# Forward pass of a hybrid S5, attention, retention and LRU layer stack

A Trainium2 kernel in raw Bass, and a series of changes to it. Each change is traced through the code, then its result is given.

The kernel runs 256 tokens of width 2048 through an S5 mixer with a GLU, two gated feed-forward blocks, a dilated attention block and two layers that mix retention, differential attention and a linear recurrence. Every weight matrix in `plan` is streamed by the sync engine in chunks into the eight slots of `raw`; ScalarE makes the rounded part `whi`, VectorE the remainder `wlo`, and TensorE accumulates three products per chunk in PSUM panels of 512 columns. Working buffers are placed by hand with `at(kb, ...)`, so buffers of different phases share the same SBUF bytes. Ordering between engines is by explicit semaphores: `raw_ready`, `hi_done`, `lo_done` and `chunk_used` pace the weight stream, `evac_done` paces the PSUM panels, and the `Links` helper makes an engine wait for its own earlier instruction.

## The inputs

The reference program's inputs, by name, type and shape:

~~~text
x: float32 [1, 256, 2048]
mix_norm: float32 [2, 2048]
ffn_norm: float32 [2, 2048]
ssm_a_re: float32 [1, 128, 64]
ssm_a_im: float32 [1, 128, 64]
ssm_log_dt: float32 [1, 128]
ssm_b_re: float32 [1, 128, 64, 16]
ssm_b_im: float32 [1, 128, 64, 16]
ssm_c_re: float32 [1, 128, 16, 64]
ssm_c_im: float32 [1, 128, 16, 64]
ssm_d: float32 [1, 2048]
w_glu: float32 [1, 2048, 4096]
kv_norm: float32 [2048]
w_kv: float32 [2048, 4096]
k_norm: float32 [128]
w_q: float32 [1, 2048, 6144]
q_norm: float32 [1, 3, 128]
w_o: float32 [1, 2048, 2048]
w_gate_up: float32 [2, 2048, 11264]
w_down: float32 [2, 5632, 2048]
positions_2: int32 [1, 256]
pre_norm_g_2: float32 [2, 2048]
w_in_2: float32 [2, 2048, 6656]
diff_lambda_q1_2: float32 [2, 64]
diff_lambda_k1_2: float32 [2, 64]
diff_lambda_q2_2: float32 [2, 64]
diff_lambda_k2_2: float32 [2, 64]
diff_subln_g_2: float32 [2, 128]
lru_conv_w_2: float32 [2, 4, 768]
lru_conv_b_2: float32 [2, 768]
lru_wa_2: float32 [2, 8, 96, 96]
lru_ba_2: float32 [2, 768]
lru_wx_2: float32 [2, 8, 96, 96]
lru_bx_2: float32 [2, 768]
lru_lambda_2: float32 [2, 768]
w_out_2: float32 [2, 2048, 2048]
post_norm_g_2: float32 [2, 2048]
~~~

## The kernel

This version passes the check below. Parts that the changes do not touch are left out, as marked.

~~~python
import math
from contextlib import ExitStack
import numpy as np
import concourse.bass as bass
from concourse import mybir
F32 = mybir.dt.float32
F32R = mybir.dt.float32r
BF16 = mybir.dt.bfloat16
I32 = mybir.dt.int32
ALU = mybir.AluOpType
ACT = mybir.ActivationFunctionType
AX = mybir.AxisListType
P = 128
T = 256
TB = T // P
D = 2048
KT = D // P
DFF = 5632
EPS = 1e-6
PANEL = 512
CK = 2
RAW = 8
AHEAD = 6
SPLIT = 2
HEADS, DH = 16, 128
NG = 3
RH, DIFH = 6, 4
RW, DW, LW = RH * DH, DIFH * DH, 768
LB, LBW = 8, 96
DIN = 4 * RW + 4 * DW + 2 * LW
C_RQ, C_RK, C_RV, C_RG = 0, RW, 2 * RW, 3 * RW
C_DQ, C_DK, C_DV, C_DG = 4 * RW, 4 * RW + DW, 4 * RW + 2 * DW, 4 * RW + 3 * DW
C_LX, C_LG = 4 * RW + 4 * DW, 4 * RW + 4 * DW + LW
NLAYER2 = 2
BIG = 1.0e30
MAGIC = 12582912.0
TWO_PI_BELOW = 6.2831850
C1 = 6.28125
C2 = float(np.float32(round((2 * math.pi - C1) * 2**21) / 2**21))
C3 = 2 * math.pi - C1 - C2
KB = 1024
class Gemm:
    def __init__(self, name, w, chunks, panels, cols, chunk0, panel0, slot_uses):
        self.name, self.w, self.chunks, self.panels, self.cols = name, w, chunks, panels, cols
        self.chunk0, self.panel0, self.slot_uses = chunk0, panel0, list(slot_uses)
        self.first = int(name == "glu")
        self.per = [chunks // RAW + (s < chunks % RAW) for s in range(RAW)]
    def chunk(self, q, k):
        return q * self.chunks + (self.chunk0 + k)
    def raw_count(self, q, k):
        s = k % RAW
        return q * (16 * self.per[s]) + 16 * (self.slot_uses[s] + k // RAW + 1)
    def done(self, q):
        return (q + 1) * self.chunks + (self.chunk0 + SPLIT)
    def evacuated(self, q):
        return q + (self.panel0 + 3)
    @property
    def all_evacuated(self):
        return self.panel0 + self.panels + 2
def plan(w):
    plain = lambda i, j: i * (2 * PANEL) + j * PANEL
    table = [
        ("glu", w["w_glu"][0], D, 8, lambda i, j: i * PANEL + ((1 - j) * D - PANEL)),
        ("gu0", w["w_gate_up"][0], D, 22, lambda i, j: i * PANEL + j * DFF),
        ("dn0", w["w_down"][0], DFF, 4, plain),
        ("k", w["w_kv"], D, 4, plain),
        ("v", w["w_kv"], D, 4, lambda i, j: i * (2 * PANEL) + (j * PANEL + D)),
        ("q", w["w_q"][0], D, 12, plain),
        ("o", w["w_o"][0], D, 4, plain),
        ("gu1", w["w_gate_up"][1], D, 22, lambda i, j: i * PANEL + j * DFF),
        ("dn1", w["w_down"][1], DFF, 4, plain),
    ]
    for l in range(NLAYER2):
        table += [(f"in{l}", w["w_in_2"][l], D, 13, plain), (f"out{l}", w["w_out_2"][l], D, 4, plain)]
    gemms, chunk0, panel0, uses = {}, 0, 0, [0] * RAW
    for name, ap, k, panels, cols in table:
        g = Gemm(name, ap, k // (P * CK), panels, cols, chunk0, panel0, uses)
        gemms[name] = g
        chunk0 += g.chunks * panels
        panel0 += panels
        uses = [u + n * panels for u, n in zip(uses, g.per)]
    return gemms
def heads_in_turn(eng, a, b, last=None):
# ... lines 84 to 86 left out
    b(0, 0)
    with eng.Fori(0, HEADS // 2 - 1) as n:
        for j in range(2):
            a(n * 2 + (j + 2), j)
# ... lines 91 to 96 left out
    def __init__(self, eng, sem):
        self.eng, self.sem, self.n = eng, sem, 0
    def link(self, instruction):
        self.n += 1
        instruction.then_inc(self.sem, 1)
        self.eng.wait_ge(self.sem, self.n)
GAINS = ["mix0", "ffn0", "kv", "mix1", "ffn1", "pre0", "pre1", "skip"]
TURNS = ["mix0", "ffn0", "kv", "mix1", "ffn1", "pre0", None, "pre1", None]
T_MIX0, T_FFN0, T_KV, T_MIX1, T_FFN1 = range(5)
T_PRE, T_OUT = (5, 7), (6, 8)
N_MIX0, N_FFN0, N_KV, N_FFN1 = range(4)
N_PRE = (4, 5)
def program(nc, w, c, out):
    G = plan(w)
    with ExitStack() as ctx:
        def sb(name, shape, dt=F32):
            return ctx.enter_context(nc.sbuf_tensor(name, shape, dt))
        def sem(name):
            return ctx.enter_context(nc.semaphore(name))
# ... lines 116 to 126 left out
        ps = ctx.enter_context(nc.psum_tensor("ps", [P, 8, 512], F32))
        def at(kb, name, shape, dt=F32):
            with ExitStack() as scope:
                if kb:
                    scope.enter_context(nc.sbuf_tensor(f"before_{name}", [P, int(kb * KB // 4)], F32))
                return scope.enter_context(nc.sbuf_tensor(name, shape, dt))
# ... lines 133 to 151 left out
        hd_sd = sem("hd_sd")
        nrm_ssq, nrm_ms, nrm_sd, xn_ready = sem("nrm_ssq"), sem("nrm_ms"), sem("nrm_sd"), sem("xn_ready")
        tr_ready, tr_hi, tr_lo = sem("tr_ready"), sem("tr_hi"), sem("tr_lo")
        head_link, s5_link = sem("head_link"), sem("s5_link")
# ... lines 156 to 170 left out
        tval = at(100, "s5_tval", [P, T])
        us = at(101, "s5_us", [P, T])
        bx = at(102, "s5_bx", [P, 2, 4, 2, 16])
        cx = at(103, "s5_cx", [P, 2, 2, 64])
        bt = at(104, "s5_bt", [P, 2, P])
        ct3 = at(105, "s5_ct3", [P, 3, P])
        b_re = at(107, "s5_b_re", [P, 64, 16])
        b_im = at(111, "s5_b_im", [P, 64, 16])
        par = at(115, "s5_par", [P, 20, 64])
        a_rows = at(121, "s5_a_rows", [P, P])
        dt_rows = at(121.5, "s5_dt_rows", [64, 2])
        dt_wide = at(122, "s5_dt_wide", [64, 2, 64])
        parity = at(122.5, "s5_parity", [P, 4])
        gain_rows = at(123, "gain_rows", [P, P])
        absf = at(124, "s5_absf", [P, 4, T])
        s5_in = sem("s5_in")
        s5_a_tr, s5_dt_wide, s5_dt_tr = sem("s5_a_tr"), sem("s5_dt_wide"), sem("s5_dt_tr")
        s5_log, s5_exp = sem("s5_log"), sem("s5_exp")
        s5_par = sem("s5_par")
        s5_stage = sem("s5_stage")
        s5_tr = sem("s5_tr")
        s5_bt, s5_ct = sem("s5_bt"), sem("s5_ct")
        s5_b = sem("s5_b")
        s5_rot = sem("s5_rot")
        s5_turn, s5_whole, s5_frac = sem("s5_turn"), sem("s5_whole"), sem("s5_frac")
# ... lines 196 to 199 left out
        s5_g, s5_gh, s5_gl = sem("s5_g"), sem("s5_gh"), sem("s5_gl")
        qT = at(40, "qT", [P, NG * HEADS, T])
        kT = at(88, "kT", [P, HEADS, T])
        vt = at(104, "v_tok", [P, TB, HEADS * DH])
        dist = at(120, "dist", [P, NG * 128 + NG * 256])
        qst = at(124.5, "q_stage", [P, 2, NG, T])
        score = at(130.5, "score", [P, 2, 1152])
        wsum = at(32, "wsum", [P, 2, 384])
        wT = at(35, "wT", [P, 384])
        vst = at(36.5, "v_stage", [P, 2, TB, DH])
        slope = at(139.5, "slope", [P, HEADS, NG])
        at_small = at(139.75, "at_small", [P, 16])
        negm, den, rden = at_small[:, 0:4], at_small[:, 4:8], at_small[:, 8:12]
        qkg = at(140.25, "qk_gain", [P, 4])
        gqk = at(140.5, "gqk", [P, NG])
        hssq = at(139.875, "hssq", [P, 3, TB, 4])
        at_in, gqk_ready = sem("at_in"), sem("gqk_ready")
        at_stage, at_sc, at_bias, at_max = sem("at_stage"), sem("at_sc"), sem("at_bias"), sem("at_max")
        at_exp, at_w, at_pt, at_wt = sem("at_exp"), sem("at_w"), sem("at_pt"), sem("at_wt")
        at_pv, at_oh, at_o = sem("at_pv"), sem("at_oh"), sem("at_o")
        rope_a = at(0, "rope_a", [P, 4, 768])
        rT = at(12, "ret_T", [P, 2 * RH, T])
        dT = at(24, "dif_T", [P, 2 * DIFH, T])
        sq2 = at(0, "sq2", [P, TB, RW + DW])
        dw = at(32, "dif_w", [P, 384])
        dwT = at(33.5, "dif_wT", [P, 384])
        sub_g = at(141, "sub_g", [P, DH])
        lam_v = at(141.5, "lam_v", [P, 4, 64])
        lam_p = at(140, "lam_p", [P, 2, 64])
        proj = at(56, "proj", [P, TB, DIN])
        post_g = at(56, "post_g", [P, D])
        decay = at(108, "decay", [P, RH, 384])
        rope_cs = at(117, "rope_cs", [P, 2, TB, 96])
        rope_t = at(118.5, "rope_t", [P, 4, TB, 96])
        pos_i = at(121.5, "pos_i", [P, TB], I32)
        inv = at(121.75, "inv_freq", [P, 96])
        causal = at(122.25, "causal", [P, 384])
        m2 = at(123.75, "m2_small", [P, 64])
        ra = at(124, "ret_a", [P, 2, 384])
        ds = at(127, "dif_s", [P, 2, 2, 384])
        lru_x = at(0, "lru_x", [LBW, LB, T + 3])
        lru_c = at(8.25, "lru_c", [LBW, LB, T])
# ... lines 242 to 264 left out
        l_ht, mix_done = sem("l_ht"), sem("mix_done")
        y_ssq, y_ms, y_sd, res_added = sem("y_ssq"), sem("y_ms"), sem("y_sd"), sem("res_added")
        block = ctx.enter_context(nc.Block())
        def panel_ps(j):
            return ps[:, 2 * j:2 * j + 2, :]
        def x_written(v):
            return [(x_in, 16), (glu_added, 4), (evac_done, G["dn0"].all_evacuated),
                    (evac_done, G["o"].all_evacuated), (evac_done, G["dn1"].all_evacuated),
                    (res_added, 2)][v]
        @block.sync
        def _(sp):
            sp.dma_start(x[:], w["x"][0].rearrange("(b p) d -> p b d", p=P)).then_inc(x_in, 16)
            sp.dma_start(ident[:], c["ident"]).then_inc(ident_in, 16)
            rows = [w["mix_norm"][0], w["ffn_norm"][0], w["kv_norm"], w["mix_norm"][1], w["ffn_norm"][1],
                    w["pre_norm_g_2"][0], w["pre_norm_g_2"][1], w["ssm_d"][0]]
            for n, row in enumerate(rows):
                sp.dma_start(gain_rows[KT * n:KT * n + KT, :], row.rearrange("(k p) -> k p", p=P)).then_inc(par_in, 16)
            def load(g, q, col):
                for k in range(g.chunks):
                    sp.wait_ge(lo_done, g.chunk(q, k) + 1)
                    sp.dma_start(raw[:, k % RAW], g.w[k * CK * P:(k + 1) * CK * P, bass.ds(col, PANEL)]
                                 .rearrange("(t p) n -> p t n", p=P)).then_inc(raw_ready[k % RAW], 16)
            for g in G.values():
                with sp.Fori(g.first, g.panels // 2 + g.first) as i:
                    for j in range(2):
                        load(g, i * 2 + (j - 2 * g.first), g.cols(i, j))
                if g.panels % 2:
                    load(g, g.panels - 1, g.cols(g.panels // 2, 0))
            sp.wait_ge(res_added, 2 * NLAYER2)
            sp.dma_start(out[0].rearrange("(b p) d -> p b d", p=P), x[:]).then_inc(out_done, 16)
            sp.wait_ge(out_done, 16)
        @block.gpsimd
        def _(pool):
            pl = Links(pool, pool_link)
            pool.nop().then_inc(s5_frac, 1)
            pl.link(pool.memset(half_pi[:], math.pi / 2))
            pool.nop().then_inc(const_ready, 1)
            state_major = lambda a: a[0].rearrange("(j g) p h -> (g p) j h", g=2)
            pool.dma_start(a_rows[0:64, :], w["ssm_a_re"][0].rearrange("(j g) p -> j (g p)", g=2)).then_inc(s5_in, 16)
            pool.dma_start(a_rows[64:128, :], w["ssm_a_im"][0].rearrange("(j g) p -> j (g p)", g=2)).then_inc(s5_in, 16)
            pool.dma_start(dt_rows[:], w["ssm_log_dt"][0].rearrange("(j g) -> j g", g=2)).then_inc(s5_in, 16)
            pool.dma_start(tval[:], c["tval"]).then_inc(s5_in, 16)
            pool.dma_start(parity[:], c["parity"]).then_inc(s5_in, 16)
            pool.dma_start(b_re[:], state_major(w["ssm_b_re"])).then_inc(s5_in, 16)
            pool.dma_start(b_im[:], state_major(w["ssm_b_im"])).then_inc(s5_in, 16)
            pool.dma_start(c_re[:], w["ssm_c_re"][0].rearrange("g h p -> (g h) p")
                           .rearrange("(k q) p -> q k p", q=P)).then_inc(s5_in, 16)
            pool.dma_start(c_im[:], w["ssm_c_im"][0].rearrange("g h p -> (g h) p")
                           .rearrange("(k q) p -> q k p", q=P)).then_inc(s5_in, 16)
            pool.wait_ge(s5_in, 16 * 9)
            pool.wait_ge(s5_par, 2)
            pool.wait_ge(tr_hi, 8)
            def s5_stages(i, par_i):
                pool.wait_ge(s5_cs, i + 1)
                pool.tensor_tensor(turn[:, par_i], par[:, 8, bass.ds(i * 4, 4)].unsqueeze(2).to_broadcast([P, 4, T]),
                                   tval[:].unsqueeze(1).to_broadcast([P, 4, T]), ALU.mult).then_inc(s5_turn, 1)
                pool.wait_ge(s5_tr, i + 1)
                for n, b in enumerate((bb_re, bb_im)):
                    pool.tensor_tensor(bx[:, n], b[:, bass.ds(i * 4, 4), :].unsqueeze(2).to_broadcast([P, 4, 2, 16]),
                                       parity[:, 2:4].unsqueeze(1).unsqueeze(3).to_broadcast([P, 4, 2, 16]), ALU.mult)
                for n, cc in enumerate((c_re, c_im)):
                    pool.tensor_tensor(cx[:, n], cc[:, bass.ds(i, 1), :].to_broadcast([P, 2, 64]),
                                       parity[:, 0:2].unsqueeze(2).to_broadcast([P, 2, 64]), ALU.mult)
                pool.wait_ge(s5_b, i + 1)
                pool.tensor_copy(us[:], uT[:, bass.ds(i, 1), :].rearrange("p a t -> p (a t)")).then_inc(s5_stage, 1)
                pool.wait_ge(s5_whole, i + 1)
                pool.tensor_tensor(turn[:, par_i], turn[:, par_i], whole[:], ALU.subtract).then_inc(s5_frac, 1)
            with pool.Fori(0, KT // 2) as n:
                for j in range(2):
                    s5_stages(n * 2 + j, j)
            pool.wait_ge(x_done, 2 * 11 + 2)
            pool.wait_ge(evac_done, G["dn0"].all_evacuated)
            pool.dma_start(dist[:], c["dist"]).then_inc(at_in, 16)
            pool.dma_start(slope[:], c["slope"]).then_inc(at_in, 16)
            pool.dma_start(qkg[:, 0:NG], w["q_norm"][0].rearrange("g e -> e g"),
                           ).then_inc(at_in, 16)
            pool.dma_start(qkg[:, NG:NG + 1], w["k_norm"].rearrange("(e a) -> e a", a=1)).then_inc(at_in, 16)
            pool.wait_ge(gqk_ready, 1)
            pool.wait_ge(x_done, 2 * 27 + 2)
            pool.wait_ge(evac_done, G["q"].all_evacuated)
            def at_stages(h, j):
                pool.wait_ge(at_pv, h + 1)
                pool.tensor_tensor(qst[:, j], qT[:].rearrange("p (g h) t -> p g h t", g=NG)[:, :, bass.ds(h, 1), :]
                                   .rearrange("p g a t -> p g (a t)"),
                                   gqk[:].unsqueeze(2).to_broadcast([P, NG, T]), ALU.mult)
                pool.tensor_copy(vst[:, j], vt[:, :, bass.ds(h * DH, DH)]).then_inc(at_stage, 1)
            with pool.Fori(0, HEADS // 2) as n:
                for j in range(2):
                    at_stages(n * 2 + j, j)
# ... lines 354 to 357 left out
            for l in range(NLAYER2):
                if l:
                    pool.wait_ge(mix_done, 4 * l)
                for n, name in enumerate(("q1", "k1", "q2", "k2")):
                    pool.dma_start(lam_v[:, n, :], w[f"diff_lambda_{name}_2"][l].partition_broadcast(P)).then_inc(b2l_in, 16)
                pool.dma_start(sub_g[:], w["diff_subln_g_2"][l].partition_broadcast(P)).then_inc(b2l_in, 16)
                pool.dma_start(lru_rows[0:32, :], w["lru_conv_w_2"][l].rearrange("a (n p) -> (a n) p", p=LBW)).then_inc(lru_in, 16)
                for n, name in enumerate(("conv_b", "ba", "bx", "lambda")):
# ... lines 366 to 373 left out
        def _(act):
            al = Links(act, act_link)
            def split(g, q, ks):
                for k in ks:
                    act.wait_ge(raw_ready[k % RAW], g.raw_count(q, k))
                    act.wait_ge(chunk_used, g.chunk(q, k) + 1)
                    act.activation(whi[:, k % SPLIT], raw[:, k % RAW], ACT.Copy).then_inc(hi_done, 1)
            def whole_panel(g, q):
                act.wait_ge(chunk_used, g.done(q))
            def gate(g, q, j, func):
                whole_panel(g, q)
                act.wait_ge(evac_done, g.evacuated(q) - 1)
                act.activation(gbuf[:], panel_ps(j), func).then_inc(evac_done, 1)
            def store(g, q, j, dst):
                whole_panel(g, q)
                act.activation(dst, panel_ps(j), ACT.Copy).then_inc(evac_done, 1)
            def raw_heads(g, q, j, n):
                whole_panel(g, q)
                act.wait_ge(head_norm, n + 1)
                act.activation(gbuf[:], panel_ps(j), ACT.Copy).then_inc(evac_done, 1)
            def head_sd(n):
                act.wait_ge(hd_ms, n + 1)
                act.activation(hssq[:, 1], hssq[:, 0], ACT.Sqrt).then_inc(hd_sd, 1)
            def hidden_hi(xi, i):
                for u in range(2):
                    act.wait_ge(x_tr, xi * 2 + (u + 3))
                    act.activation(hh[:, bass.ds(i * 4 + 2 * u, 2), :],
                                   ps[:, 4 + u, :].rearrange("p (a t) -> p a t", a=2), ACT.Copy).then_inc(x_hi_done, 1)
            def heads_T(xi, dst, h0):
                for u in range(2):
                    act.wait_ge(x_tr, xi * 2 + (u + 3))
                    act.activation(dst[:, bass.ds(h0 + 2 * u, 2), :],
                                   ps[:, 4 + u, :].rearrange("p (a t) -> p a t", a=2), ACT.Copy).then_inc(x_done, 1)
            def panels(g, evac, after=None):
                def one(q, j, first=False):
                    split(g, q, range(2))
                    if not first:
                        evac(q - 1, 1 - j)
                    split(g, q, range(2, g.chunks))
                    if after and not first:
                        after(q - 1, 1 - j)
                one(0, 0, True)
                one(1, 1)
                pairs = g.panels // 2
                if pairs > 2:
                    with act.Fori(1, pairs) as i:
                        for j in range(2):
                            one(i * 2 + j, j)
                elif pairs == 2:
                    for j in range(2):
                        one(2 + j, j)
                last = 2 * pairs - 1
                if g.panels % 2:
                    one(g.panels - 1, 0)
                    last = g.panels - 1
                evac(last, last % 2)
                if after:
                    after(last, last % 2)
            def norm(v):
                act.wait_ge(*x_written(v))
                for b in range(TB):
                    if b:
                        act.wait_ge(nrm_ssq, 2 * v + b)
                    act.activation(junk[:], x[:, b, :], ACT.Square, accum_out=ssq[:, b:b + 1]).then_inc(nrm_ssq, 1)
                act.wait_ge(nrm_ms, v + 1)
                act.activation(sdev[:], msq[:], ACT.Sqrt).then_inc(nrm_sd, 1)
            def turn_hi(v):
                gain = TURNS[v]
                for u in range(8):
                    act.wait_ge(tr_ready, 8 * v + u + 1)
                    for kk in range(2):
                        kt = 2 * u + kk
                        src = ps[:, 4 + u % 4, kk * T:(kk + 1) * T]
                        dst = uT[:, kt, :] if v == T_MIX0 else xh[:, kt, :]
                        scale = 1.0 if gain is None else gains[:, GAINS.index(gain), kt:kt + 1]
                        last = act.activation(dst, src, ACT.Copy, scale=scale)
                    last.then_inc(tr_hi, 1)
# ... lines 451 to 460 left out
            al.link(act.activation(par[:, 9, :], par[:, 8, :], ACT.Abs))
            act.activation(par[:, 11, :], par[:, 9, :], ACT.Sin, bias=half_pi[:], scale=-TWO_PI_BELOW).then_inc(s5_exp, 1)
            def s5_trig(i, j):
                act.wait_ge(s5_frac, i + 2)
                act.wait_ge(s5_q, i + 1)
                act.activation(cs[:, j, 1], turn[:, j], ACT.Sin, scale=TWO_PI_BELOW)
                act.activation(absf[:], turn[:, j], ACT.Abs).then_inc(act_link, 1)
                act.wait_ge(act_link, i + 2)
                act.activation(cs[:, j, 0], absf[:], ACT.Sin, bias=half_pi[:], scale=-TWO_PI_BELOW).then_inc(s5_cs, 1)
            def s5_mats(i):
                act.wait_ge(s5_tr, i + 2)
                act.wait_ge(s5_b, i + 1)
                act.activation(bt[:], ps[:, 4, 0:2 * P].rearrange("p (a t) -> p a t", a=2), ACT.Copy).then_inc(s5_bt, 1)
                act.wait_ge(s5_y, i + 1)
                act.activation(ct3[:, 0, :], ps[:, 4, 2 * P:3 * P], ACT.Copy)
                act.activation(ct3[:, 1:3, :], ps[:, 4, 2 * P:4 * P].rearrange("p (a t) -> p a t", a=2),
                               ACT.Copy, scale=-1.0).then_inc(s5_ct, 1)
# ... lines 478 to 490 left out
            def ffn(layer):
                g, x0 = G[f"gu{layer}"], (0, 27)[layer]
                def one(i, j, first=False):
                    q = i * 2 + j
                    split(g, q, range(2))
                    if j == 1:
                        gate(g, q - 1, 0, ACT.Silu)
                    split(g, q, range(2, g.chunks))
                    if j == 0 and not first:
                        hidden_hi(i + (x0 - 1), i - 1)
# ... lines 501 to 512 left out
            def head_panels(g, n0, dst):
                def evac(q, j):
                    raw_heads(g, q, j, q + n0)
                    head_sd(q + n0)
                panels(g, evac, lambda q, j: heads_T(q + (n0 + 11), dst, q * 4))
# ... lines 518 to 521 left out
            def at_a(h, j):
                act.wait_ge(at_max, h + 1)
                for b, (lo, hi) in enumerate(((0, 384), (384, 1152))):
                    last = act.activation(score[:, j, lo:hi], score[:, j, lo:hi], ACT.Exp,
                                          bias=negm[:, 2 * j + b:2 * j + b + 1],
                                          accum_out=den[:, 2 * j + b:2 * j + b + 1])
                last.then_inc(at_exp, 1)
            def at_b(h, j):
                act.wait_ge(at_pt, h + 1)
                act.activation(wT[:], ps[:, 6, 0:384], ACT.Copy).then_inc(at_wt, 1)
                act.wait_ge(at_pv, h + 3)
                act.activation(xh[:, bass.ds(h, 1), :].rearrange("p a t -> p (a t)"), ps[:, 7, 0:T],
                               ACT.Copy).then_inc(at_oh, 1)
# ... lines 535 to 541 left out
            al.link(act.activation(rope_t[:, 1], rope_t[:, 0], ACT.Abs))
            act.activation(rope_cs[:, 0], rope_t[:, 1], ACT.Sin, bias=half_pi[:], scale=-TWO_PI_BELOW).then_inc(rope_ready, 1)
            for l in range(NLAYER2):
                act.wait_ge(lam_dot, l + 1)
# ... lines 546 to 571 left out
                def d_b(h):
                    act.wait_ge(d_pt, DIFH * l + h + 1)
                    act.activation(dwT[:], ps[:, 0, 0:384], ACT.Copy).then_inc(d_wt, 1)
                    act.wait_ge(d_o, DIFH * l + h + 1)
                    act.activation(tok[:, :, RW + DH * h:RW + DH * h + DH], ps[:, 2 + h % 2, 0:TB * DH]
                                   .rearrange("p (b e) -> p b e", b=TB), ACT.Copy).then_inc(d_ev, 1)
                for h in range(DIFH):
# ... lines 579 to 596 left out
                act.wait_ge(l_la, l + 1)
                act.activation(lru_x[:, :, 0:T], lru_r[:], ACT.Exp).then_inc(l_a, 1)
                act.activation(lru_y[:], lru_r[:], ACT.Tanh, scale=-1.0).then_inc(l_a, 1)
                act.wait_ge(l_a, 3 * l + 2)
                act.activation(lru_r[:], lru_x[:, :, 0:T], ACT.Square).then_inc(l_a, 1)
                act.wait_ge(l_m, l + 1)
                act.activation(lru_y[:], lru_r[:], ACT.Sqrt).then_inc(l_mq, 1)
                turn_hi(T_OUT[l])
                g = G[f"out{l}"]
                panels(g, lambda q, j: store(g, q, j, tok[:, :, bass.ds(q * PANEL, PANEL)]))
                act.wait_ge(evac_done, g.all_evacuated)
                for b in range(TB):
                    if b:
                        act.wait_ge(y_ssq, 2 * l + b)
                    act.activation(junk[:], tok[:, b, :], ACT.Square, accum_out=ssq[:, b:b + 1]).then_inc(y_ssq, 1)
                act.wait_ge(y_ms, l + 1)
                act.activation(sdev[:], msq[:], ACT.Sqrt).then_inc(y_sd, 1)
        @block.tensor
        def _(pe):
            pe.nop().then_inc(chunk_used, SPLIT)
            for start in (s5_tr, s5_b, s5_y):
                pe.nop().then_inc(start, 1)
            for start in (x_tr, at_pv):
                pe.nop().then_inc(start, 2)
            def chunk(g, q, j, k, hi, lo):
                pe.wait_ge(lo_done, g.chunk(q, k) + (AHEAD + 1))
                for t in range(CK):
                    kt = CK * k + t
                    for b in range(TB):
                        tokens = slice(b * P, b * P + P)
                        for n, (xs, ws) in enumerate(((hi, whi), (hi, wlo), (lo, whi))):
                            last = pe.matmul(ps[:, 2 * j + b, :], xs[:, kt, tokens], ws[:, k % SPLIT, t, :],
                                             start=kt == 0 and n == 0,
                                             stop=kt == CK * g.chunks - 1 and n == 2)
                last.then_inc(chunk_used, 1)
            def panel(g, q, j, hi=xh, lo=xl, between=None):
                pe.wait_ge(evac_done, g.evacuated(q) - 2)
                for k in range(g.chunks):
                    chunk(g, q, j, k, hi, lo)
                    if between and k == 5:
                        between()
            def panels(g, hi=xh, lo=xl, after=None):
                def one(q, j, first=False):
                    panel(g, q, j, hi, lo, (lambda: after(q - 1, 1 - j)) if after and not first else None)
                one(0, 0, True)
                one(1, 1)
                pairs = g.panels // 2
                if pairs > 2:
                    with pe.Fori(1, pairs) as i:
                        for j in range(2):
                            one(i * 2 + j, j)
                elif pairs == 2:
                    for j in range(2):
                        one(2 + j, j)
                if g.panels % 2:
                    one(g.panels - 1, 0)
                if after:
                    after(g.panels - 1, 1)
# ... lines 655 to 724 left out
                def hidden(i):
                    turn_hbuf(i + x0, evac_done, g.evacuated(i * 2 + 1))
# ... lines 727 to 766 left out
            for l in range(NLAYER2):
# ... lines 768 to 781 left out
                def r_scores(h):
                    if h >= 2:
                        pe.wait_ge(r_a, RH * l + h - 1)
                    q, k = rT[:, h, :], rT[:, RH + h, :]
                    pe.matmul(ps[:, h % 2, 0:T], k[:, 0:P], q, start=True, stop=True)
                    pe.matmul(ps[:, h % 2, T:T + P], k[:, P:T], q[:, P:T], start=True, stop=True).then_inc(r_s, 1)
                def r_values(h):
# ... lines 789 to 794 left out
                    pe.matmul(o[:, DH:2 * DH], a[:, P:T], v[:, 0, :], start=True, stop=False)
                    pe.matmul(o[:, DH:2 * DH], a[:, T:T + P], v[:, 1, :], start=False, stop=True).then_inc(r_o, 1)
                r_scores(0)
                for h in range(RH):
# ... lines 799 to 811 left out
                def d_values(h):
# ... lines 813 to 828 left out
                    pe.matmul(o[:, DH:2 * DH], dwT[:, P:T], v[:, 0, :], start=True, stop=False)
                    pe.matmul(o[:, DH:2 * DH], dwT[:, T:T + P], v[:, 1, :], start=False, stop=True).then_inc(d_o, 1)
                d_scores(0)
                for h in range(DIFH):
# ... lines 833 to 863 left out
        def _(dve):
# ... lines 865 to 870 left out
            def split(g, q, ks):
                for k in ks:
                    dve.wait_ge(hi_done, g.chunk(q, k) + 1)
                    dve.wait_ge(chunk_used, g.chunk(q, k) + 1)
                    dve.tensor_tensor(wlo[:, k % SPLIT], raw[:, k % RAW], whi[:, k % SPLIT].bitcast(F32),
                                      ALU.subtract).then_inc(lo_done, 1)
            def product(g, q, j):
                dve.wait_ge(chunk_used, g.done(q))
                dve.wait_ge(evac_done, g.evacuated(q) - 1)
                dve.tensor_tensor(hbuf[:], panel_ps(j), gbuf[:], ALU.mult).then_inc(evac_done, 1)
            def residual(g, q, j):
                dve.wait_ge(chunk_used, g.done(q))
                cols = x[:, :, bass.ds(q * PANEL, PANEL)]
                dve.tensor_tensor(cols, panel_ps(j), cols, ALU.add).then_inc(evac_done, 1)
            def hidden_lo(fi, i):
                for u in range(2):
                    dve.wait_ge(x_hi_done, fi * 2 + (u + 1))
                    tiles = bass.ds(i * 4 + 2 * u, 2)
                    dve.tensor_tensor(hl[:, tiles, :], ps[:, 4 + u, :].rearrange("p (a t) -> p a t", a=2),
                                      hh[:, tiles, :].bitcast(F32), ALU.subtract).then_inc(x_done, 1)
            def panels(g, evac):
                def one(q, j, first=False):
                    split(g, q, range(2))
                    if not first:
                        evac(q - 1, 1 - j)
                    split(g, q, range(2, g.chunks))
                one(0, 0, True)
                one(1, 1)
                pairs = g.panels // 2
                if pairs > 2:
                    with dve.Fori(1, pairs) as i:
                        for j in range(2):
                            one(i * 2 + j, j)
                elif pairs == 2:
                    for j in range(2):
                        one(2 + j, j)
                last = 2 * pairs - 1
                if g.panels % 2:
                    one(g.panels - 1, 0)
                    last = g.panels - 1
                evac(last, last % 2)
            def root_mean(ready, count, ms, sd):
                dve.wait_ge(ready, count)
                dve.tensor_scalar(msq[:], ssq[:], 1.0 / D, EPS, ALU.mult, ALU.add).then_inc(ms, 1)
                dve.wait_ge(*sd)
                link(dve.reciprocal(rstd[:], sdev[:]))
            def norm(v):
                root_mean(nrm_ssq, 2 * v + 2, nrm_ms, (nrm_sd, v + 1))
                for b in range(TB):
                    dve.tensor_scalar(tok[:, b, :], x[:, b, :], rstd[:, b:b + 1], None, ALU.mult).then_inc(xn_ready, 1)
# ... lines 921 to 940 left out
            def turns_of(phi, ang, n):
                link(dve.tensor_scalar(n, ang, 1.0 / (2 * math.pi), MAGIC, ALU.mult, ALU.add))
                link(dve.tensor_scalar(n, n, MAGIC, None, ALU.subtract))
                for part in (C1, C2, C3):
                    link(dve.scalar_tensor_tensor(ang, n, -part, ang, ALU.mult, ALU.add))
                link(dve.tensor_scalar(phi, ang, 1.0 / (2 * math.pi), 0.5, ALU.mult, ALU.min))
                return dve.tensor_scalar(phi, phi, -0.5, None, ALU.max)
            V = lambda n: par[:, n, :]
            dve.wait_ge(s5_in, 16 * 9)
            dve.tensor_copy(dt_wide[:], dt_rows[:].unsqueeze(2).to_broadcast([64, 2, 64])).then_inc(s5_dt_wide, 1)
            norm(N_MIX0)
            dve.wait_ge(s5_a_tr, 1)
# ... lines 953 to 984 left out
            def s5_round(i, j):
                dve.wait_ge(s5_turn, i + 1)
                dve.wait_ge(s5_frac, i + 1)
                dve.tensor_scalar(whole[:], turn[:, j], MAGIC, MAGIC, ALU.add, ALU.subtract).then_inc(s5_whole, 1)
# ... lines 989 to 1016 left out
            def s5_skip(i):
                dve.wait_ge(s5_y, i + 2)
                u = uT[:, bass.ds(i, 1), :].rearrange("p a t -> p (a t)")
                dve.scalar_tensor_tensor(u, u, gains[:, GAINS.index("skip"), bass.ds(i, 1)], ps[:, 5, 0:T],
                                         ALU.mult, ALU.add).then_inc(s5_z, 1)
# ... lines 1022 to 1028 left out
            for n in range(4):
                dve.wait_ge(s5_gh, n + 1)
                dve.tensor_tensor(xl[:, 4 * n:4 * n + 4, :], uT[:, 4 * n:4 * n + 4, :],
                                  xh[:, 4 * n:4 * n + 4, :].bitcast(F32), ALU.subtract).then_inc(s5_gl, 1)
            def glu(q, j):
                if j == 0:
                    return
                g = G["glu"]
                product(g, q, j)
                dve.wait_ge(evac_done, g.evacuated(q))
                cols = x[:, :, bass.ds((q - 1) * (PANEL // 2), PANEL)]
                dve.tensor_tensor(cols, cols, hbuf[:], ALU.add).then_inc(glu_added, 1)
            panels(G["glu"], glu)
            def ffn(layer):
                g, x0 = G[f"gu{layer}"], (0, 27)[layer]
                def one(i, j, first=False):
                    q = i * 2 + j
                    split(g, q, range(2))
# ... lines 1047 to 1067 left out
            def head_rms(g, q, n, xi):
# ... lines 1069 to 1074 left out
                dve.wait_ge(head_link, n * 3 + 2)
                dve.tensor_scalar(hssq[:, 0], hssq[:, 0], 1.0 / DH, EPS, ALU.mult, ALU.add).then_inc(hd_ms, 1)
                dve.wait_ge(hd_sd, n + 1)
                dve.reciprocal(hssq[:, 2], hssq[:, 1]).then_inc(head_link, 1)
# ... lines 1079 to 1085 left out
            dve.wait_ge(at_in, 64)
            dve.tensor_scalar(gqk[:], qkg[:, 0:NG], qkg[:, NG:NG + 1], DH ** -0.5, ALU.mult, ALU.mult).then_inc(gqk_ready, 1)
            def at_a(h, j):
                dve.wait_ge(at_sc, h + 1)
# ... lines 1090 to 1113 left out
            def at_c(h, j):
                dve.wait_ge(at_oh, h + 1)
                flat = lambda t: t[:, bass.ds(h, 1), :].rearrange("p a t -> p (a t)")
                dve.tensor_tensor(flat(xl), ps[:, 7, 0:T], flat(xh).bitcast(F32), ALU.subtract).then_inc(at_o, 1)
# ... lines 1118 to 1129 left out
            for l in range(NLAYER2):
                lam_init = 0.8 - 0.6 * math.exp(-0.3 * l)
                dve.wait_ge(b2l_in, 16 * 5 * (l + 1))
                link(dve.tensor_tensor(lam_p[:], lam_v[:, 0:4:2, :], lam_v[:, 1:4:2, :], ALU.mult))
                dve.tensor_reduce(lam_e, lam_p[:], AX.X, ALU.add).then_inc(lam_dot, 1)
                dve.wait_ge(lam_exp, l + 1)
                link(dve.tensor_tensor(lam_col, lam_e[:, 0:1], lam_e[:, 1:2], ALU.subtract))
# ... lines 1137 to 1177 left out
                def d_b(h):
# ... lines 1179 to 1189 left out
                    if h:
                        dve.wait_ge(d_pt, DIFH * l + h)
                    dve.tensor_tensor(dw[:], ds[:, h % 2, 0, :], ds[:, h % 2, 1, :], ALU.subtract).then_inc(d_w, 1)
                for h in range(DIFH):
                    d_a(h)
# ... lines 1195 to 1201 left out
                link(dve.tensor_reduce(heads2, by_head(sq2[:]), AX.X, ALU.add))
                dve.tensor_scalar(hs2, hs2, 1.0 / DH, EPS, ALU.mult, ALU.add).then_inc(h_ms, 1)
                dve.wait_ge(h_sd, l + 1)
                link(dve.reciprocal(hs2, hs2_sd))
# ... lines 1206 to 1237 left out
                for k in range(4):
                    for n in range(LB):
                        src = lru_x[:, n, k:k + T]
                        if k == 0:
                            last = dve.tensor_scalar(lru_c[:, n, :], src, lru_p[:, 0, n:n + 1], lru_p[:, 4, n:n + 1],
                                                     ALU.mult, ALU.add)
                        else:
                            last = dve.scalar_tensor_tensor(lru_c[:, n, :], src, lru_p[:, k, n:n + 1],
                                                            lru_c[:, n, :], ALU.mult, ALU.add)
# ... lines 1247 to 1249 left out
                dve.wait_ge(l_sig, LB * (l + 1))
                dve.tensor_tensor(lru_r[:], lru_r[:], tt(5).unsqueeze(2).to_broadcast([LBW, LB, T]), ALU.mult).then_inc(l_la, 1)
                link(dve.tensor_tensor(lru_i[:], lru_i[:], lru_c[:], ALU.mult))
                dve.wait_ge(l_a, 3 * l + 3)
# ... lines 1254 to 1266 left out
                panels(G[f"out{l}"], lambda q, j: None)
                root_mean(y_ssq, 2 * l + 2, y_ms, (y_sd, l + 1))
                dve.wait_ge(pg_in, 16 * (l + 1))
                for b in range(TB):
                    last = dve.scalar_tensor_tensor(tok[:, b, :], tok[:, b, :], rstd[:, b:b + 1], post_g[:],
                                                    ALU.mult, ALU.mult)
                link(last)
                dve.wait_ge(evac_done, G[f"out{l}"].all_evacuated)
                for b in range(TB):
                    dve.tensor_tensor(x[:, b, :], x[:, b, :], tok[:, b, :], ALU.add).then_inc(res_added, 1)
def tables():
    t = np.arange(T)
    c = {"ident": np.eye(P, dtype=np.float32)}
    c["tval"] = np.broadcast_to(t - P, (P, T)).astype(np.float32)
    rows = np.arange(P)[:, None]
    c["parity"] = np.concatenate([(rows // 16) % 2 == np.arange(2), rows // 64 == np.arange(2)], axis=1).astype(np.float32)
    d = t[:, None] - t[None, :]
    keep = [(d >= 0) & (d % dil == 0) & (d <= win) for win, dil in ((128, 1), (512, 4), (2048, 16))]
    far = [np.where(k, d, BIG).astype(np.float32) for k in keep]
    c["dist"] = np.concatenate([f[0:P, 0:P] for f in far] + [f[P:T, :] for f in far], axis=1)
    s = np.exp2(-8.0 * np.arange(1, NG * HEADS + 1) / (NG * HEADS)).reshape(HEADS, NG)
    c["slope"] = np.broadcast_to(-s, (P, HEADS, NG)).astype(np.float32)
    mask = np.where(d >= 0, 0.0, -BIG)
    c["causal"] = np.concatenate([mask[0:P, 0:P], mask[P:T, :]], axis=1).astype(np.float32)
    log_g = np.log1p(-np.exp2(-5.0 - np.arange(RH)))
    full = np.where(d >= 0, np.exp(np.maximum(d, 0)[None] * log_g[:, None, None]), 0.0) * DH ** -0.5
    full = full.transpose(2, 0, 1)
    c["decay"] = np.concatenate([full[0:P], full[P:T, :, P:T]], axis=2).astype(np.float32)
    inv_r = 1.0 / (10000.0 ** np.linspace(0.0, 1.0, DH // 2))
    inv_d = 1.0 / (10000.0 ** (np.arange(0, DH // 2, 2) / (DH // 2)))
    c["inv"] = np.broadcast_to(np.concatenate([inv_r, inv_d]), (P, 96)).astype(np.float32)
    return {k: np.ascontiguousarray(v) for k, v in c.items()}
def kernel(**inputs):
    import concourse.bacc as bacc
    from concourse.bass_utils import run_bass_kernel_spmd
    nc = bacc.Bacc("TRN2", target_bir_lowering=False, num_devices=1)
    arrays, w, c = {}, {}, {}
    for group, source, prefix in ((w, inputs, "in"), (c, tables(), "const")):
        for name, a in source.items():
            a = np.ascontiguousarray(a)
            key = f"{prefix}_{name}"
            arrays[key] = a
            group[name] = nc.dram_tensor(key, a.shape, mybir.dt.from_np(a.dtype), kind="ExternalInput").ap()
    out = nc.dram_tensor("out_x", (1, T, D), F32, kind="ExternalOutput").ap()
    with nc.allow_non_contiguous_dma(reason="a few small parameter vectors and tables go to columns"):
        program(nc, w, c, out)
    r = run_bass_kernel_spmd(nc, [arrays], core_ids=[0])
    return r.results[0]["out_x"]
~~~

## The check

Each version is built for the chip and then run in the instruction-level simulator with its race detector on. The run must end, and the outputs must be finite and agree with the reference within bounds. A version can fail by a data race (a PSUM bank conflict among them), a semaphore race, a deadlock, NaN or inf, wrong values, a read of memory that it has not written, or a refusal by the build. The simulator fills memory that was never written with NaN and refuses most reads of bytes that still belong to an earlier tile.

## Change 1, to the kernel above

~~~diff
--- before.py
+++ after.py
@@ -43,7 +43,6 @@
     def __init__(self, name, w, chunks, panels, cols, chunk0, panel0, slot_uses):
         self.name, self.w, self.chunks, self.panels, self.cols = name, w, chunks, panels, cols
         self.chunk0, self.panel0, self.slot_uses = chunk0, panel0, list(slot_uses)
-        self.first = int(name == "glu")
         self.per = [chunks // RAW + (s < chunks % RAW) for s in range(RAW)]
     def chunk(self, q, k):
         return q * self.chunks + (self.chunk0 + k)
@@ -60,7 +59,7 @@
 def plan(w):
     plain = lambda i, j: i * (2 * PANEL) + j * PANEL
     table = [
-        ("glu", w["w_glu"][0], D, 8, lambda i, j: i * PANEL + ((1 - j) * D - PANEL)),
+        ("glu", w["w_glu"][0], D, 8, lambda i, j: i * PANEL + (1 - j) * D),
         ("gu0", w["w_gate_up"][0], D, 22, lambda i, j: i * PANEL + j * DFF),
         ("dn0", w["w_down"][0], DFF, 4, plain),
         ("k", w["w_kv"], D, 4, plain),
@@ -180,7 +179,7 @@
         a_rows = at(121, "s5_a_rows", [P, P])
         dt_rows = at(121.5, "s5_dt_rows", [64, 2])
         dt_wide = at(122, "s5_dt_wide", [64, 2, 64])
-        parity = at(122.5, "s5_parity", [P, 4])
+        parity = at(122.5, "s5_parity", [P, 2])
         gain_rows = at(123, "gain_rows", [P, P])
         absf = at(124, "s5_absf", [P, 4, T])
         s5_in = sem("s5_in")
@@ -210,8 +209,8 @@
         slope = at(139.5, "slope", [P, HEADS, NG])
         at_small = at(139.75, "at_small", [P, 16])
         negm, den, rden = at_small[:, 0:4], at_small[:, 4:8], at_small[:, 8:12]
-        qkg = at(140.25, "qk_gain", [P, 4])
-        gqk = at(140.5, "gqk", [P, NG])
+        qkg = at(38.5, "qk_gain", [P, 4])
+        gqk = at(38.75, "gqk", [P, NG])
         hssq = at(139.875, "hssq", [P, 3, TB, 4])
         at_in, gqk_ready = sem("at_in"), sem("gqk_ready")
         at_stage, at_sc, at_bias, at_max = sem("at_stage"), sem("at_sc"), sem("at_bias"), sem("at_max")
@@ -223,9 +222,9 @@
         sq2 = at(0, "sq2", [P, TB, RW + DW])
         dw = at(32, "dif_w", [P, 384])
         dwT = at(33.5, "dif_wT", [P, 384])
-        sub_g = at(141, "sub_g", [P, DH])
-        lam_v = at(141.5, "lam_v", [P, 4, 64])
-        lam_p = at(140, "lam_p", [P, 2, 64])
+        sub_g = at(35, "sub_g", [P, DH])
+        lam_v = at(35.5, "lam_v", [P, 4, 64])
+        lam_p = at(36.5, "lam_p", [P, 2, 64])
         proj = at(56, "proj", [P, TB, DIN])
         post_g = at(56, "post_g", [P, D])
         decay = at(108, "decay", [P, RH, 384])
@@ -285,9 +284,9 @@
                     sp.dma_start(raw[:, k % RAW], g.w[k * CK * P:(k + 1) * CK * P, bass.ds(col, PANEL)]
                                  .rearrange("(t p) n -> p t n", p=P)).then_inc(raw_ready[k % RAW], 16)
             for g in G.values():
-                with sp.Fori(g.first, g.panels // 2 + g.first) as i:
+                with sp.Fori(0, g.panels // 2) as i:
                     for j in range(2):
-                        load(g, i * 2 + (j - 2 * g.first), g.cols(i, j))
+                        load(g, i * 2 + j, g.cols(i, j))
                 if g.panels % 2:
                     load(g, g.panels - 1, g.cols(g.panels // 2, 0))
             sp.wait_ge(res_added, 2 * NLAYER2)
@@ -297,7 +296,8 @@
         def _(pool):
             pl = Links(pool, pool_link)
             pool.nop().then_inc(s5_frac, 1)
-            pl.link(pool.memset(half_pi[:], math.pi / 2))
+            pool.memset(half_pi[:], math.pi / 2)
+            pl.link(pool.memset(bx[:], 0.0))
             pool.nop().then_inc(const_ready, 1)
             state_major = lambda a: a[0].rearrange("(j g) p h -> (g p) j h", g=2)
             pool.dma_start(a_rows[0:64, :], w["ssm_a_re"][0].rearrange("(j g) p -> j (g p)", g=2)).then_inc(s5_in, 16)
@@ -320,11 +320,12 @@
                                    tval[:].unsqueeze(1).to_broadcast([P, 4, T]), ALU.mult).then_inc(s5_turn, 1)
                 pool.wait_ge(s5_tr, i + 1)
                 for n, b in enumerate((bb_re, bb_im)):
-                    pool.tensor_tensor(bx[:, n], b[:, bass.ds(i * 4, 4), :].unsqueeze(2).to_broadcast([P, 4, 2, 16]),
-                                       parity[:, 2:4].unsqueeze(1).unsqueeze(3).to_broadcast([P, 4, 2, 16]), ALU.mult)
+                    for g in range(2):
+                        rows = slice(64 * g, 64 * g + 64)
+                        pool.tensor_copy(bx[rows, n, :, g, :], b[rows, bass.ds(i * 4, 4), :])
                 for n, cc in enumerate((c_re, c_im)):
                     pool.tensor_tensor(cx[:, n], cc[:, bass.ds(i, 1), :].to_broadcast([P, 2, 64]),
-                                       parity[:, 0:2].unsqueeze(2).to_broadcast([P, 2, 64]), ALU.mult)
+                                       parity[:].unsqueeze(2).to_broadcast([P, 2, 64]), ALU.mult)
                 pool.wait_ge(s5_b, i + 1)
                 pool.tensor_copy(us[:], uT[:, bass.ds(i, 1), :].rearrange("p a t -> p (a t)")).then_inc(s5_stage, 1)
                 pool.wait_ge(s5_whole, i + 1)
@@ -432,8 +433,6 @@
             def norm(v):
                 act.wait_ge(*x_written(v))
                 for b in range(TB):
-                    if b:
-                        act.wait_ge(nrm_ssq, 2 * v + b)
                     act.activation(junk[:], x[:, b, :], ACT.Square, accum_out=ssq[:, b:b + 1]).then_inc(nrm_ssq, 1)
                 act.wait_ge(nrm_ms, v + 1)
                 act.activation(sdev[:], msq[:], ACT.Sqrt).then_inc(nrm_sd, 1)
@@ -606,8 +605,6 @@
                 panels(g, lambda q, j: store(g, q, j, tok[:, :, bass.ds(q * PANEL, PANEL)]))
                 act.wait_ge(evac_done, g.all_evacuated)
                 for b in range(TB):
-                    if b:
-                        act.wait_ge(y_ssq, 2 * l + b)
                     act.activation(junk[:], tok[:, b, :], ACT.Square, accum_out=ssq[:, b:b + 1]).then_inc(y_ssq, 1)
                 act.wait_ge(y_ms, l + 1)
                 act.activation(sdev[:], msq[:], ACT.Sqrt).then_inc(y_sd, 1)
@@ -1278,8 +1275,7 @@
     t = np.arange(T)
     c = {"ident": np.eye(P, dtype=np.float32)}
     c["tval"] = np.broadcast_to(t - P, (P, T)).astype(np.float32)
-    rows = np.arange(P)[:, None]
-    c["parity"] = np.concatenate([(rows // 16) % 2 == np.arange(2), rows // 64 == np.arange(2)], axis=1).astype(np.float32)
+    c["parity"] = ((np.arange(P)[:, None] // 16) % 2 == np.arange(2)).astype(np.float32)
     d = t[:, None] - t[None, :]
     keep = [(d >= 0) & (d % dil == 0) & (d <= win) for win, dil in ((128, 1), (512, 4), (2048, 16))]
     far = [np.where(k, d, BIG).astype(np.float32) for k in keep]
~~~

The change simplifies the `glu` columns, moves five small buffers, fills `bx` by half-partition copies over a zeroed background, narrows `parity`, and removes the waits on `nrm_ssq` and `y_ssq` between the two Square activations. Two things are to be checked: whether the successive writes of `junk` are ordered without those waits, and whether the uncopied blocks of `bx` stay zero through every `s5_stages` call.

TB is 2, and both passes of `norm` run `act.activation(junk[:], x[:, b, :], ACT.Square, accum_out=ssq[:, b:b + 1])`, so each writes the whole of `junk`. At v = 0 the only wait in `norm` before the second Square is `act.wait_ge(*x_written(v))`, on `x_in`, ahead of the first pass. The first Square raises `nrm_ssq`, but ACT issues the second without reading it. The Trainium skill's page "ScalarE: Activation LUTs" measures back-to-back ACTIVATEs as overlapping, so issue order gives no completion. The two writes of `junk` are unordered. The sums land in separate columns of `ssq`, so the check's ordering rule breaks, not the sums.

In `bx` the copies fill `bx[rows, n, :, g, :]`, 128 of 256 floats per partition, the same ones in all 16 calls; the other blocks keep their zeros. The copies from partition 64 hold a second fault, since no wait for Pool's own completion separates them from the 128-partition Pool work just before them. They stand behind `pool.wait_ge(tr_hi, 8)`, fed by normalised tokens, whose `root_mean` needs `nrm_ssq` at 2. The two Squares are met first.

Verdict: it fails with a data race.

Result: the version failed with a data race.

~~~text
RaceCondition: Single-core race (core 0)
WRITE(junk) without proper synchronization with prior op WRITE(junk) which is Activation instruction #2, but this WRITE is only synchronized with Activation instructions through #0.
Prior Instruction I-2645 : ACT Activation wait:S[x_in]>=16 out=[dt.bfloat16@junk_set:[[2048, 128], [1, 2048]], dt.float32@ssq_set:[[2, 128], [1, 1]]] in=[dt.float32@x_res_set:[[4096, 128], [1, 2048]], 0, 1, 0] func=ActivationFunctionType.Square  update:S[nrm_ssq]++1
Current Instruction I-2646 : ACT Activation out=[dt.bfloat16@junk_set:[[2048, 128], [1, 2048]], dt.float32@ssq_set+1:[[2, 128], [1, 1]]] in=[dt.float32@x_res_set+2048:[[4096, 128], [1, 2048]], 0, 1, 0] func=ActivationFunctionType.Square  update:S[nrm_ssq]++1
~~~

## Change 2, to the kernel above

~~~diff
--- before.py
+++ after.py
@@ -43,7 +43,6 @@
     def __init__(self, name, w, chunks, panels, cols, chunk0, panel0, slot_uses):
         self.name, self.w, self.chunks, self.panels, self.cols = name, w, chunks, panels, cols
         self.chunk0, self.panel0, self.slot_uses = chunk0, panel0, list(slot_uses)
-        self.first = int(name == "glu")
         self.per = [chunks // RAW + (s < chunks % RAW) for s in range(RAW)]
     def chunk(self, q, k):
         return q * self.chunks + (self.chunk0 + k)
@@ -60,7 +59,7 @@
 def plan(w):
     plain = lambda i, j: i * (2 * PANEL) + j * PANEL
     table = [
-        ("glu", w["w_glu"][0], D, 8, lambda i, j: i * PANEL + ((1 - j) * D - PANEL)),
+        ("glu", w["w_glu"][0], D, 8, lambda i, j: i * PANEL + (1 - j) * D),
         ("gu0", w["w_gate_up"][0], D, 22, lambda i, j: i * PANEL + j * DFF),
         ("dn0", w["w_down"][0], DFF, 4, plain),
         ("k", w["w_kv"], D, 4, plain),
@@ -285,9 +284,9 @@
                     sp.dma_start(raw[:, k % RAW], g.w[k * CK * P:(k + 1) * CK * P, bass.ds(col, PANEL)]
                                  .rearrange("(t p) n -> p t n", p=P)).then_inc(raw_ready[k % RAW], 16)
             for g in G.values():
-                with sp.Fori(g.first, g.panels // 2 + g.first) as i:
-                    for j in range(2):
-                        load(g, i * 2 + (j - 2 * g.first), g.cols(i, j))
+                with sp.Fori(0, g.panels // 2) as i:
+                    load(g, i * 2, g.cols(i, 0))
+                    load(g, i * 2 + 1, g.cols(i, 1) if g.name != "glu" else sp.snap(g.cols(i, 0)) - D)
                 if g.panels % 2:
                     load(g, g.panels - 1, g.cols(g.panels // 2, 0))
             sp.wait_ge(res_added, 2 * NLAYER2)
~~~

The change removes the `first` offset, starts every load loop at zero, and gives the second `glu` panel a column computed as the snapped first column minus `D`. Two things are to be checked: whether the snapped value minus `D` gives the right column, within `w_glu`, in every iteration, and whether the panel indices passed to `load` keep the `lo_done` waits matched to their chunks.

PANEL is 512 and D is 2048. In the kernel above `i` ran from 1 to 4 for `glu`, giving `i * PANEL + D - PANEL`, that is 2048, 2560, 3072 and 3584 for the first panel of each pair, and 0, 512, 1024 and 1536 for the second. Now `i` runs from 0 to 3 and `g.cols(i, 0)` is `i * PANEL + D`, the same four values. `sp.snap(g.cols(i, 0)) - D` stands inside the `Fori` body and is evaluated before its `load`, while `i` is unchanged, so it gives 0 to 1536 in steps of 512. The widest access still ends at 3584 + 512 = 4096.

The panel index was `i * 2 + (j - 2 * g.first)`, 0 to 7 over those trips; `i * 2` and `i * 2 + 1` over 0 to 3 give 0 to 7 again. With 2048 / 256 = 8 chunks, `sp.wait_ge(lo_done, g.chunk(q, k) + 1)` asks for 1 to 64 in order, once each. For every other matrix `first` was 0, and its indices and columns are unaltered. Each chunk meets its own wait.

Verdict: it passes the check.

Result: the version passed the check.

## Change 3, on top of change 2

~~~diff
--- before.py
+++ after.py
@@ -285,8 +285,8 @@
                                  .rearrange("(t p) n -> p t n", p=P)).then_inc(raw_ready[k % RAW], 16)
             for g in G.values():
                 with sp.Fori(0, g.panels // 2) as i:
-                    load(g, i * 2, g.cols(i, 0))
-                    load(g, i * 2 + 1, g.cols(i, 1) if g.name != "glu" else sp.snap(g.cols(i, 0)) - D)
+                    for j in range(2):
+                        load(g, i * 2 + j, g.cols(i, j))
                 if g.panels % 2:
                     load(g, g.panels - 1, g.cols(g.panels // 2, 0))
             sp.wait_ge(res_added, 2 * NLAYER2)
~~~

The change replaces the two written-out `load` calls, and the snapped column of the second `glu` panel, with a loop over `j` that passes `g.cols(i, j)` for every matrix. Two things are to be checked: whether `i * PANEL + (1 - j) * D` reaches the DMA as the right column for both `glu` panels, and whether `i * 2 + j` keeps the `lo_done` counts in `load` unchanged.

`j` comes from Python's `range(2)`, so `(1 - j) * D` is a constant: 2048 for the first panel and 0 for the second. With `i` from 0 to 3 the column is 2048, 2560, 3072 and 3584, then 0, 512, 1024 and 1536. In the version it starts from the second column was `i * PANEL + D` snapped, less D, which equals `i * PANEL`. The column is now an expression in the loop variable, lowered to register operations by the assembler, and `i` stays fixed within a trip, so all eight DMAs of a `load` address one column. The first panel and every other matrix were already passed this way. Both `glu` columns are right.

`i * 2 + j` is `i * 2` for j = 0 and `i * 2 + 1` for j = 1, so `load` is called in the same order with q from 0 to 7. `g.chunk(q, k)` is 8q + k for `glu`, and the waits on `lo_done` still ask for 1 to 64. `raw_ready[k % RAW]` gains 16 per `glu` panel, as `raw_count` expects.

Verdict: it passes the check.

Result: the version passed the check.

## Change 4, on top of change 3

~~~diff
--- before.py
+++ after.py
@@ -179,7 +179,7 @@
         a_rows = at(121, "s5_a_rows", [P, P])
         dt_rows = at(121.5, "s5_dt_rows", [64, 2])
         dt_wide = at(122, "s5_dt_wide", [64, 2, 64])
-        parity = at(122.5, "s5_parity", [P, 4])
+        parity = at(122.5, "s5_parity", [P, 2])
         gain_rows = at(123, "gain_rows", [P, P])
         absf = at(124, "s5_absf", [P, 4, T])
         s5_in = sem("s5_in")
@@ -209,8 +209,8 @@
         slope = at(139.5, "slope", [P, HEADS, NG])
         at_small = at(139.75, "at_small", [P, 16])
         negm, den, rden = at_small[:, 0:4], at_small[:, 4:8], at_small[:, 8:12]
-        qkg = at(140.25, "qk_gain", [P, 4])
-        gqk = at(140.5, "gqk", [P, NG])
+        qkg = at(38.5, "qk_gain", [P, 4])
+        gqk = at(38.75, "gqk", [P, NG])
         hssq = at(139.875, "hssq", [P, 3, TB, 4])
         at_in, gqk_ready = sem("at_in"), sem("gqk_ready")
         at_stage, at_sc, at_bias, at_max = sem("at_stage"), sem("at_sc"), sem("at_bias"), sem("at_max")
@@ -296,7 +296,8 @@
         def _(pool):
             pl = Links(pool, pool_link)
             pool.nop().then_inc(s5_frac, 1)
-            pl.link(pool.memset(half_pi[:], math.pi / 2))
+            pool.memset(half_pi[:], math.pi / 2)
+            pl.link(pool.memset(bx[:], 0.0))
             pool.nop().then_inc(const_ready, 1)
             state_major = lambda a: a[0].rearrange("(j g) p h -> (g p) j h", g=2)
             pool.dma_start(a_rows[0:64, :], w["ssm_a_re"][0].rearrange("(j g) p -> j (g p)", g=2)).then_inc(s5_in, 16)
@@ -319,11 +320,12 @@
                                    tval[:].unsqueeze(1).to_broadcast([P, 4, T]), ALU.mult).then_inc(s5_turn, 1)
                 pool.wait_ge(s5_tr, i + 1)
                 for n, b in enumerate((bb_re, bb_im)):
-                    pool.tensor_tensor(bx[:, n], b[:, bass.ds(i * 4, 4), :].unsqueeze(2).to_broadcast([P, 4, 2, 16]),
-                                       parity[:, 2:4].unsqueeze(1).unsqueeze(3).to_broadcast([P, 4, 2, 16]), ALU.mult)
+                    for g in range(2):
+                        rows = slice(64 * g, 64 * g + 64)
+                        pool.tensor_copy(bx[rows, n, :, g, :], b[rows, bass.ds(i * 4, 4), :])
                 for n, cc in enumerate((c_re, c_im)):
                     pool.tensor_tensor(cx[:, n], cc[:, bass.ds(i, 1), :].to_broadcast([P, 2, 64]),
-                                       parity[:, 0:2].unsqueeze(2).to_broadcast([P, 2, 64]), ALU.mult)
+                                       parity[:].unsqueeze(2).to_broadcast([P, 2, 64]), ALU.mult)
                 pool.wait_ge(s5_b, i + 1)
                 pool.tensor_copy(us[:], uT[:, bass.ds(i, 1), :].rearrange("p a t -> p (a t)")).then_inc(s5_stage, 1)
                 pool.wait_ge(s5_whole, i + 1)
@@ -1277,8 +1279,7 @@
     t = np.arange(T)
     c = {"ident": np.eye(P, dtype=np.float32)}
     c["tval"] = np.broadcast_to(t - P, (P, T)).astype(np.float32)
-    rows = np.arange(P)[:, None]
-    c["parity"] = np.concatenate([(rows // 16) % 2 == np.arange(2), rows // 64 == np.arange(2)], axis=1).astype(np.float32)
+    c["parity"] = ((np.arange(P)[:, None] // 16) % 2 == np.arange(2)).astype(np.float32)
     d = t[:, None] - t[None, :]
     keep = [(d >= 0) & (d % dil == 0) & (d <= win) for win, dil in ((128, 1), (512, 4), (2048, 16))]
     far = [np.where(k, d, BIG).astype(np.float32) for k in keep]
~~~

The change zeroes `bx` once and fills its diagonal blocks with half-partition copies instead of a masked multiply, narrows `parity` to two columns, and moves `qkg` and `gqk` to 38.5 and 38.75 KB. Two things are to be checked: whether the uncopied blocks of `bx` remain zero until the last `s5_stages` call, and whether `qkg` and `gqk` share no bytes with data live during attention.

`bx` is zeroed once, at 102 to 103 KB between `us` and `cx`. The copies write `bx[rows, n, :, g, :]`: g = 0 in partitions 0 to 63 and g = 1 in 64 to 127, the same blocks in all 16 calls, so the others stay zero. In attention, `vst` ends at 38.5 KB and `qT` starts at 40, so `qkg` and `gqk` lie clear of both, though not of `hbuf`, whose 4 KB start at 36.

What decides is who executes the copies. The multiply into `turn[:, par_i]` spans 128 partitions, and core 4 reads 64 to 79 of `par` and `tval`. Core k serves partitions 16k to 16k + 15 of every instruction; counted from the first row of the g = 1 copy, partition 64, core 0 reads 64 to 79 of `bb_re`. The one wait between is `pool.wait_ge(s5_tr, i + 1)`; at i = 0 TensorE's opening `pe.nop()` satisfies it, whatever Pool has done. The Trainium skill's page "GPSIMD Engine Reference" says that nothing synchronises the cores across consecutive instructions except what an instruction's own implementation does. Core 0 can reach those partitions while core 4 still reads them; two cores both reading, or both writing, the same 16 partitions at once are a hazard of the engine.

Verdict: it fails with a data race.

Result: the version failed with a data race.

~~~text
RaceCondition: Serialization hazard (Pool instruction with Q7 core 4 reading SBUF partitions 64-79 then Pool instruction with Q7 core 0 reading SBUF partitions 64-79): the earlier instruction is Pool instruction #17 and engine Pool is only synchronized with Pool instructions through #6 when the current instruction issues; two Q7 cores both reading, or both writing, the same 16 SBUF partitions at the same time can corrupt data and hang the Pool engine (seen on trn2 hardware). Make the Pool engine wait for the earlier instruction's completion before it issues the current one.
Earlier instruction:
I-2443 :  PL TensorTensor out=[dt.float32@s5_turn_set:[[2048, 128], [1, 1024]]] in=[dt.float32@s5_par_set:R[Pool_tmp_2450][[1280, 128], [1, 4], [0, 256]], dt.float32@s5_tval_set:[[256, 128], [0, 4], [1, 256]]] op=AluOpType.mult  update:S[s5_turn]++1
[cut]
~~~
